# A change to a kernel

A Trainium2 kernel in Tile. Each change is traced through the code before it is run; then its result is given, and at the end why.

## The inputs

From the reference program:

~~~python
D_MODEL = 2048
BATCH = 1
SEQ = 256
DEPTH = 1
CTX_LEN = 256
GRID_W = 64
HEAD_DIM = 64
N_Q_HEADS = D_MODEL // (2 * HEAD_DIM)
N_KV_HEADS = N_Q_HEADS // 4
ATTN_WIDTH = N_Q_HEADS * HEAD_DIM
KV_WIDTH = N_KV_HEADS * HEAD_DIM
POOL_WINDOWS = (2, 4, 8, 16)
POOL_GROUPS = len(POOL_WINDOWS)
POOL_WIDTH = D_MODEL - ATTN_WIDTH
POOL_GROUP_DIM = POOL_WIDTH // POOL_GROUPS
MIX_WIDTH = ATTN_WIDTH + POOL_WIDTH
IN_WIDTH = ATTN_WIDTH + 2 * KV_WIDTH + POOL_WIDTH
D_FF = 4 * D_MODEL
WINDOW = 128
BLOCK = 128
ROPE_BASE = 10000.0
N_MOD = 6
EPS = 1e-6
NEG_INF = -1e30
HEAD_DIM_2 = 128
N_HEADS = 4
BRANCH_WIDTH = N_HEADS * HEAD_DIM_2
N_BRANCHES = 4
DIFF_DIM = HEAD_DIM_2 // 2
IDX_HEADS = 16
IDX_DIM = 64
TOPK_MAX = 256
DILATED_CONFIGS = ((128, 1), (512, 4), (2048, 16))
N_BUCKETS = 32
MAX_DISTANCE = 2048
BLOCK_Q = 128
RMS_EPS = 1e-6
N_BIAS_HEADS = 3 * N_HEADS
QKV_COLS = 3 * BRANCH_WIDTH
IN_OFFSETS = tuple(int(o) for o in np.cumsum(IN_SIZES)[:-1])
def setup_inputs(seed=0):
    out = dict(first_inputs(seed))
    for name, value in second_inputs(seed + 1).items():
        if name != "x":
            out[name + "_2"] = value
    return out
def setup_inputs(seed=0):
    import zlib
    import numpy as np
    out = dict(_drawn_inputs(seed))
    spreads = {}
    factors = {'ctx': 2.785,
     'norm_attn_w': 8.0,
     'norm_mlp_w': 4.705,
     'attn_sink': 8.0,
     'diff_lq1_2': 200.0,
     'diff_lk1_2': 6.645,
     'diff_lq2_2': 45.368,
     'diff_lk2_2': 14.811,
     'diff_subln_w_2': 4.587}
    for name, (base, spread) in spreads.items():
        noise = np.random.default_rng([zlib.crc32(name.encode()), seed]).standard_normal(out[name].shape)
        drawn = base * np.exp(spread * noise) if base else spread * noise
        out[name] = jnp.asarray(drawn.astype(out[name].dtype))
    for name, factor in factors.items():
        out[name] = (out[name] * factor).astype(out[name].dtype)
    return out
~~~

## The kernel

This version passes the check below. Parts that the changes do not touch are left out, as marked.

~~~python
from collections import deque
from contextlib import ExitStack
import concourse.bass as bass
import concourse.tile as tile
from concourse import mybir
from concourse._compat import with_exitstack
FP32 = mybir.dt.float32
F32R = mybir.dt.float32r
AF = mybir.ActivationFunctionType
OP = mybir.AluOpType
AX = mybir.AxisListType
PSUM = bass.MemoryType.PSUM
# ... lines 13 to 28 left out
def two_blocks_kernel(ctx: ExitStack, tc: tile.TileContext, I, out: bass.AP):
    nc = tc.nc
    ctx.enter_context(tc.manual_schedule())
    V, S, G, PE = nc.vector, nc.scalar, nc.gpsimd, nc.tensor
    const = ctx.enter_context(tc.tile_pool(name="const", bufs=1))
    raw_p = ctx.enter_context(tc.tile_pool(name="raw", bufs=RAW))
    w_p = ctx.enter_context(tc.tile_pool(name="w", bufs=5))
# ... lines 36 to 38 left out
    ps_p = ctx.enter_context(tc.tile_pool(name="ps", bufs=1, space=PSUM))
    banks = {"acc": 4, "ada": 1, "b": 3}
    def bank(shape, name="bk", tag="b"):
        return ps_p.tile(shape, FP32, tag=tag, name=name, bufs=banks[tag])
    def xtile(tag, dt=F32R, shape=(128, 4, 256)):
        return xr.tile(list(shape), dt, tag=tag, name="x" + tag)
    def act(out_, in_, func=AF.Copy, **kw):
        S.activation(out=out_, in_=in_, func=func, **kw)
    def sub_lo(lo, full, hi):
        V.tensor_tensor(out=lo, in0=full, in1=hi.bitcast(FP32), op=OP.subtract)
    def bc(ap, shape):
        return ap.to_broadcast(shape)
    hp, lp, cq = deque(), deque(), deque()
    ctx_on = [False]
    def step(q):
        while q:
# ... lines 55 to 61 left out
    def beside(w):
        due[0] += w
        while due[0] >= 1:
            due[0] -= 1
            step(lp)
    def tick():
        if not step(hp) and ctx_on[0]:
            step(cq)
        beside(lp_rate[0])
    def drain(q):
        while step(q):
# ... lines 73 to 75 left out
    AHEAD = 3
# ... lines 77 to 86 left out
            w_units.append((i, h))
        return i
    def add_direct(kind, key, k, src):
        i = len(items)
        items.append((kind, key, k, src))
        units.append((i, 0))
        return i
    def issue():
        i = state["issued"]
        if i >= len(items):
            return
        if items[i][1] is None:
            raws[i] = ahead_of(i)
            state["issued"] += 1
            return issue()
        if i < extra["until"] and extra["live"] < RAW_EXTRA:
            extra["live"] += 1
            from_extra.add(i)
            r = extra["pool"].tile([128, 2048], FP32, tag="raw", name="raw", bufs=RAW_EXTRA)
        elif extra["main"] < RAW:
            extra["main"] += 1
            r = raw_p.tile([128, 2048], FP32, tag="raw", name="raw")
        else:
            return
        state["issued"] += 1
        it = items[i]
        if i in with_issue:
            with_issue.pop(i)()
        if it[0] == "w":
            _, parts, kt, n = it
            v = r[:, 0:kt * n].rearrange("p (k n) -> p k n", k=kt)
            for src, c0, c1 in parts:
                nc.sync.dma_start(v[:, :, c0:c1], src.rearrange("(k p) n -> p k n", p=128))
            raws[i] = v
        elif it[0] == "ak":
            raws[i] = r[:, 0:4 * it[3].shape[1]].rearrange("p (k n) -> p k n", k=4)
            nc.sync.dma_start(raws[i], it[3].rearrange("(k p) n -> p k n", p=128))
        else:
            raws[i] = r.rearrange("p (k n) -> p k n", k=4)
            nc.sync.dma_start(r, it[3])
    def prep():
        if state["up"] >= len(units):
            return
        i, h = units[state["up"]]
        state["up"] += 1
        it = items[i]
        while i not in raws:
            issue()
        r = raws[i]
        if it[0] == "w":
            _, parts, kt, n = it
            kh = kt // 2
            wh = w_p.tile([128, kh, n], F32R, tag="wh", name="wh")
            wl = w_p.tile([128, kh, n], F32R, tag="wl", name="wl")
            src = r[h] if parts is None else r[:, h * kh:(h + 1) * kh, :]
            act(wh, src)
            sub_lo(wl, src, wh)
            wtiles[i, h] = (wh, wl)
            state["uw"] += 1
            done = h == 1
        elif it[0] == "av":
            _, key, k, _ = it
            rf = r.rearrange("p k n -> p (k n)")
            c = cst[:, k, 0:1]
            if not g_part:
                g_part.append(extra["pool"].tile([128, 2048], FP32, tag="raw", name="g_part", bufs=RAW_EXTRA))
                V.tensor_scalar(g_part[0], rf, c, None, op0=OP.mult)
            else:
                for h_ in range(2):
                    s_ = slice(1024 * h_, 1024 * h_ + 1024)
                    V.scalar_tensor_tensor(out=g_part[0][:, s_], in0=rf[:, s_], scalar=c, in1=g_part[0][:, s_],
                                           op0=OP.mult, op1=OP.add)
            done = True
        else:
            kind, key, k, _ = it
            n_k = 4 if kind == "ak" else FILL if key == ("g", 5) else 16
            n = r.shape[2]
            if k == 0:
                accs[key] = bank([128, n], "adab", "ada")
            for j in range(4):
# ... lines 167 to 173 stand in the diff
        if done:
            raws.pop(i)
            if it[1] is None:
                return
            extra["live" if i in from_extra else "main"] -= 1
            issue()
    w_used = [0]
    def next_kind():
        return items[units[state["up"]][0]][0] if state["up"] < len(units) else None
    def ahead(n=AHEAD):
        while n and state["uw"] < min(w_used[0] + AHEAD, len(w_units)) and not (
                state["hold"] is not None and state["up"] >= state["hold"] and next_kind() != "w"):
            prep()
            n -= 1
    def take(i, h, n=AHEAD):
        w_used[0] += 1
        while (i, h) not in wtiles:
            prep()
        ahead(n)
        return wtiles.pop((i, h))
    def mm3(acc, xs, wh, wl, first, last):
        hi, lo = xs
        PE.matmul(out=acc, lhsT=hi, rhs=wh, start=first, stop=False)
        PE.matmul(out=acc, lhsT=hi, rhs=wl, start=False, stop=False)
        PE.matmul(out=acc, lhsT=lo, rhs=wh, start=False, stop=last)
    def use_item(i, k0, klast, pairs, ticks=True):
        kt = items[i][2]
        kh = kt // 2
        for h in range(2):
            wh, wl = take(i, h)
            for j in range(kh):
                k = k0 + h * kh + j
                for acc, lhs in pairs:
                    mm3(acc, lhs(k), wh[:, j], wl[:, j], k == 0, k == klast)
            if ticks:
                tick()
    def new_acc(n=512):
        return bank([128, n], "acc", "acc")
    def block(idx, lhs, n=512):
        a = [new_acc(n) for _ in range(2)]
        pairs = [(a[t], (lambda k, t=t: lhs(k, t))) for t in range(2)]
        k = 0
        total = sum(items[i][2] for i in idx)
        for i in idx:
            use_item(i, k, total - 1, pairs)
            k += items[i][2]
        return a
    def pair(order, lhs, before=None):
        acc = [[new_acc() for _ in range(2)] for _ in range(2)]
        n = max(g for _, g, _ in order)
        for e, g, i in order:
            if before:
                before(g)
            use_item(i, 4 * g, 4 * n + 3, [(acc[e][t], (lambda k, t=t: lhs(k, t))) for t in range(2)])
        return acc
    def lhs_of(hi, lo):
        def f(k, t):
            s = slice(t * 128, (t + 1) * 128)
            return hi[k // 4][:, k % 4, s], lo[k // 4][:, k % 4, s]
        return f
    def w_block(w, r0, c0, kts=16, n=512):
        return [add_w("w", [(w[r0 + 512 * g:r0 + 512 * (g + 1), c0:c0 + n], 0, n)], 4, n) for g in range(kts // 4)]
    w_ada, w_in, w_out = I["w_ada"][0], I["w_in"][0], I["w_out"][0]
    w_up, w_down = I["w_mlp_up"][0], I["w_mlp_down"][0]
    w_in2, w_out2 = I["w_in_2"][0], I["w_out_2"][0]
    w_br = I["w_branch_2"][0]
    COLS = {"q0": 0, "q1": 512, "kv": 1024, "u0": 1536, "u1": 2048}
    win_blk = {}
    GROUPS = ((0, 2), (2, 2), (4, 4), (8, 4), (12, 4))
    LAST = len(GROUPS) - 1
    def ada_k(chunk, g, k):
        k0, n = GROUPS[g]
        c = chunk * D + k0 * 128
        add_direct("ak", ("col", chunk, g), k, w_ada[512 * k:512 * (k + 1), c:c + n * 128])
    ada_q, KINDS = deque(), []
    for key, chunk in (("g", 2), ("mod", 4), ("mod", 3)):
        for k in range(16):
            ada_q.append(((key, chunk), k, w_ada[128 * k:128 * (k + 1), chunk * D:(chunk + 1) * D]))
    def ada_n(n):
        for _ in range(n):
# ... lines 254 to 260 left out
    for g, (k0, n) in enumerate(GROUPS):
        nxt = [(c, g + 1, k) for c in range(2) for k in range(4)] if g < LAST else []
        for nm in IN_ORDER[g]:
            win_blk[nm, g] = add_w("w", [(w_in[128 * k0:128 * (k0 + n), COLS[nm]:COLS[nm] + 512], 0, 512)], n, 512)
            for _ in range(2):
# ... lines 266 to 282 left out
    up_blk, down_blk, fill_unit = {}, {}, []
# ... lines 284 to 291 left out
    for c in range(4):
        for n in range(4):
            up_blk[c, n] = []
            for e, g in BOTH if c + n == 0 else [] if c == 0 and n == 1 else [(0, g) for g in range(4)]:
                up_blk[c, n].append((e, g, wtile(w_up, 512 * g, c * 2048 + (n + e) * 512)))
# ... lines 297 to 308 left out
    for nm, c0, nb in (("dsa", DSA0, 3), ("sm", 0, 0), ("idx", IDXQ0, 2), ("fox", FOX0, 3), ("diff", DIFF0, 3),
# ... lines 310 to 329 left out
    b1 = b1_stack.enter_context(tc.tile_pool(name="b1", bufs=2, reuse_waits="tile"))
# ... lines 331 to 333 left out
    crows = b1.tile([32, 128], FP32, name="crows", bufs=1)
    rows_of(crows, 0, "c", 16)
    rows_of(crows, 16, "c_ctx", 16)
    extra.update(pool=b1, until=up_blk[1, 0][0][2])
    for _ in range(2):
# ... lines 339 to 349 left out
    c1 = b1.tile([128, C1_N], FP32, name="c1", bufs=1)
    vrows = b1.tile([72, 128], FP32, name="vrows", bufs=1)
    brows = b1.tile([96, 128], FP32, name="brows", bufs=1)
# ... lines 353 to 361 left out
    for _ in range(RAW + RAW_EXTRA - 2):
        issue()
    sink = b1.tile([128, 8, 2, 2], FP32, name="sink", bufs=1)
    a = I["attn_sink"]
    sink1 = b1.tile([128, 16], FP32, name="sink1", bufs=1)
    G.dma_start(sink1, bass.AP(tensor=a.tensor, offset=a.offset, ap=[[0, 128], [1, 16]]))
    gb = {}
    def gate_bias(chunk):
        gb[chunk] = b1.tile([128, 512], FP32, tag="gb", name="gb", bufs=1)
# ... lines 371 to 379 left out
    warm = b1.tile([128, 1], FP32, name="warm", bufs=1)
# ... lines 381 to 383 left out
    sg = b1.tile([128, 32], FP32, name="sg", bufs=1)
    act(sg, bk, AF.Sigmoid)
    cst = b1.tile([128, 16, 32], FP32, name="cst", bufs=1)
    G.memset(cst, 0.0)
    V.tensor_tensor(out=cst[:, :, 0:2].rearrange("p k c -> p c k"), in0=bk.rearrange("p (c k) -> p c k", c=2),
                    in1=sg.rearrange("p (c k) -> p c k", c=2), op=OP.mult)
# ... lines 390 to 397 left out
        V.tensor_copy(out=vt, in_=bk[:, 0, 0:72])
        V.tensor_copy(out=bt, in_=bk[:, 1, 0:96])
        V.tensor_tensor(out=fnw2c, in0=fnw, in1=nw2, op=OP.mult)
    gate_bias(2)
    identr = b1.tile([128, 128], F32R, name="identr", bufs=1)
    V.tensor_copy(out=identr, in_=ident)
    maskr = b1.tile([128, 2, 128], F32R, name="maskr", bufs=1)
    mask = b1.tile([128, 2, 128], FP32, tag="p", name="mask")
    G.dma_start(mask, I["mask"])
    V.tensor_copy(out=maskr, in_=mask)
    sink8 = b1.tile([128, 8, 2, 2], FP32, name="sink8", bufs=1)
    V.tensor_copy(out=sink, in_=bc(sink1.rearrange("p (a e) -> p a e", e=2)[:, :, None, :], [128, 8, 2, 2]))
    V.tensor_scalar(sink8, sink, 8.0, None, op0=OP.mult)
# ... lines 411 to 415 left out
    def squares(x2d, ss_col, pool, j=None):
        if j is None:
            j = pool.tile([128, 512], FP32, tag="rm", name="junk")
# ... lines 419 to 421 left out
    def first_norm(src, t, i):
        for q in range(4):
            squares(src[:, t, q * 512:(q + 1) * 512], ss0[:, i, q:q + 1], b1)
        V.tensor_reduce(out=sum0[:, i:i + 1], in_=ss0[:, i], axis=AX.X, op=OP.add)
# ... lines 426 to 435 left out
    shm_col = const.tile([128, 16], FP32, name="shm_col")
# ... lines 437 to 439 left out
        act(hi, src, scale=sc)
        V.scalar_tensor_tensor(out=lo, in0=src, scalar=sc, in1=hi.bitcast(FP32), op0=OP.mult, op1=OP.subtract)
    def affine(src, hi, lo, pr, k0, sc, sh):
        v = b1.tile([128, 2, 256], FP32, tag="v", name="v")
        for j in range(2):
            k = k0 + 2 * pr + j
            act(v[:, j], src[:, j], AF.Identity, scale=sc[:, k:k + 1], bias=sh[:, k:k + 1])
        act(hi[:, 2 * pr:2 * pr + 2], v)
        sub_lo(lo[:, 2 * pr:2 * pr + 2], v, hi[:, 2 * pr:2 * pr + 2])
    cq.append(ctx_norm())
    def first_cols(rows, chunk, g):
        if chunk == 0:
            colbs[g] = bank([128, 2, 4, 2], "colb")
        hp.append(first_cols_post(rows, chunk, g, colbs[g]))
        if chunk == 1:
            hp.append(h_group(g, 0))
            cq.append(h_group(g, 1))
    def first_cols_post(rows, chunk, g, colb):
        k0, n = GROUPS[g]
        for m in range(n):
            PE.matmul(out=colb[:, chunk, m, :], lhsT=rows[:, m * 128:(m + 1) * 128], rhs=c1[:, C1_SEL:C1_SEL + 2],
                      start=True, stop=True)
        s = slice(k0, k0 + n)
# ... lines 463 to 470 left out
    def mod_cols(rows, chunk):
        bk = bank([128, 4, 4], "colr")
        for m in range(4):
            PE.matmul(out=bk[:, m, :], lhsT=rows[:, m * 128:(m + 1) * 128], rhs=ident[:, 0:128:32], start=True, stop=True)
        dst = shm_col if chunk == 3 else scm_col
        V.tensor_tensor(out=dst.rearrange("p (j m) -> p m j", j=4), in0=bk,
                        in1=bt[:, 16 * chunk:16 * chunk + 16].rearrange("p (j m) -> p m j", j=4), op=OP.add)
# ... lines 478 to 482 left out
    after_item["mod"] = lambda rows, chunk: hp.append(mod_cols(rows, chunk))
    def g_done(rows, chunk):
        g_rows[chunk] = rows
        if chunk == 2:
            V.tensor_tensor(out=gb[2], in0=rows, in1=gb[2], op=OP.add)
            g_rows[2] = gb[2]
    after_item["g"] = g_done
    def h_group(g, w):
        src, dst, tag = ((xn, hx, "X"), (cn, hc, "R"))[w]
        k0, n = GROUPS[g]
        hi, lo = xtile(tag), xtile(tag)
        for pr in range(n // 2):
            bk = bank([128, 2, 256])
            for j in range(2):
                k = k0 + 2 * pr + j
                for t in range(2):
                    PE.transpose(bk[:, j, t * 128:(t + 1) * 128], src[:, t, k * 128:(k + 1) * 128], ident)
            affine(bk, hi, lo, pr, k0, sc_col[:, :, w], sh_col[:, :, w])
            dst += [(hi[:, 2 * pr + j], lo[:, 2 * pr + j]) for j in range(2)]
            yield
    proj = {}
    def emit_until(i):
        while units[state["up"]][0] < i:
            prep()
    def in_block(nm, g, more=False):
# ... lines 508 to 511 left out
        for h in range(2):
            wh, wl = take(i, h)
            for iw, w in enumerate(who):
                while len(w) < k0 + n:
                    assert step((hp, cq)[iw])
                if h == 0:
                    a += [new_acc() for _ in range(2)]
                    keys += [(("kvc" if iw else nm), t) for t in range(2)]
                for j in range(n // 2):
                    for t in range(2):
                        s = slice(t * 128, (t + 1) * 128)
                        k = h * n // 2 + j
                        hi, lo = w[k0 + k]
                        mm3(a[2 * iw + t], (hi[:, s], lo[:, s]), wh[:, j], wl[:, j], k == 0, k == n - 1)
                        if more:
                            tick()
                    tick()
        for (nm_, t), ac in zip(keys, a):
            if nm_ not in proj:
                proj[nm_] = xtile("R" if nm_ in ("kv", "kvc") else "X", FP32, (128, 2, 512))
# ... lines 532 to 537 left out
    drain(hp)
    emit_until(win_blk["q0", 0])
    for _ in range(2):
        prep()
    while len(hx) < 2:
        step(hp)
# ... lines 544 to 550 left out
    def rope(ps, nh, t, tag):
        m = b1.tile([128, 512], FP32, tag="rm", name="rm")[:, 0:nh * 64]
# ... lines 553 to 559 left out
        V.tensor_tensor(out=p3, in0=p3, in1=bc(cos[t][:, None, :], [128, nh, 64]), op=OP.mult)
        yield
        for a in range(nh // 4):
            r = b1.tile([128, 4, 2, 64], FP32, tag=tag, name="dup")
            hs = slice(4 * a, 4 * a + 4)
# ... lines 565 to 574 left out
    def k_post(j):
# ... lines 576 to 578 left out
        else:
            kr = b1.tile([128, 4, 2, 64], FP32, tag="p", name="dup")
# ... lines 581 to 583 left out
        for _ in range(LAGK):
# ... lines 585 to 588 left out
        s = slice(j * 128, (j + 1) * 128)
        for a in range(2):
            act(KH[a][:, :, s], bk[:, 2 * a:2 * a + 2])
            sub_lo(KL[a][:, :, s], bk[:, 2 * a:2 * a + 2], KH[a][:, :, s])
        yield
    def q_post(qb, t):
        s = slice(t * 128, (t + 1) * 128)
        rs = []
        for r in rope(proj[f"q{qb}"][:, t], 8, t, "pt"):
            rs.append(r)
            yield
        for _ in range(LAG):
            yield
        for a, r in enumerate(rs[-2:]):
# ... lines 603 to 607 left out
            sub_lo(q[64:128], bk[64:128], q[64:128])
# ... lines 609 to 611 left out
    def pool(a):
        un = proj[f"u{a}"]
        pm, pw = (xtile("X", FP32, (128, 2, 2, 256)) for _ in range(2))
# ... lines 615 to 617 left out
        mx_hi[2 + a], mx_lo[2 + a] = xtile("RX"[a]), xtile("RX"[a])
        pts = []
        for g in range(2):
# ... lines 621 to 625 left out
            pt = b1.tile([128, 2, 256], FP32, tag="p", name="pt")
# ... lines 627 to 642 left out
    for _ in range(2):
        KH.append(xtile("R", shape=(128, 2, 512)))
        KL.append(xtile("R", shape=(128, 2, 512)))
    for j in (2, 0, 3, 1):
        hp.append(k_post(j))
    vn = [proj[nm][:, t, 256:512] for nm in ("kv", "kvc") for t in range(2)]
    for a in range(2):
        in_block(f"u{a}", LAST, True)
        hp.append(pool(a))
    in_block("q0", LAST, True)
    QS.append(nat.tile([128, 16, 256], F32R, tag="n2", name="QS"))
    for t in range(2):
        hp.append(q_post(0, t))
    in_block("q1", LAST, True)
    while "pool" not in done:
        step(hp)
    lp.extend(hp)
    hp.clear()
    for t in range(2):
        lp.append(q_post(1, t))
    negm = b1.tile([128, 32], FP32, name="negm", bufs=1)
    psum_ = b1.tile([128, 32], FP32, name="psum_", bufs=1)
    esk = b1.tile([128, 32], FP32, name="esk", bufs=1)
    rcp = b1.tile([128, 32], FP32, name="rcp", bufs=1)
    sinkf, sink8f = (e.rearrange("p a t e -> p (a t e)") for e in (sink, sink8))
    def attn1():
        sb, pb, ob, fin = {}, {}, {}, []
        for u in range(32 + 4):
            if u < 32:
# ... lines 672 to 679 left out
                mx = b1.tile([128, 1], FP32, tag="mx", name="mx")
                V.tensor_reduce(out=mx, in_=s, axis=AX.X, op=OP.max)
                V.tensor_scalar(negm[:, u:u + 1], mx, sink8f[:, u:u + 1], -0.125, op0=OP.max, op1=OP.mult)
                p = b1.tile([128, 512], FP32, tag="p", name="p")
# ... lines 684 to 688 left out
            if 0 <= w < 32 and w % 2 == 1:
# ... lines 690 to 698 left out
                if t == 1:
                    c = slice(w - 3, w + 1)
# ... lines 701 to 704 left out
                    rw = b1.tile([128, 2, 2, 64], FP32, tag="v", name="rw")
                    V.tensor_copy(out=rw, in_=bc(rcp[:, c].rearrange("p (t e) -> p t e", t=2)[:, :, :, None], [128, 2, 2, 64]))
                    o = b1.tile([128, 2, 128], FP32, tag="v", name="o")
# ... lines 708 to 710 left out
            if 0 <= u - 1 < 32:
# ... lines 712 to 715 left out
                pt = b1.tile([128, 4, 128], FP32, tag="pt", name="pt")
# ... lines 717 to 722 left out
            if fin and fin[0][3] < u:
                pair_, rw, o, _ = fin.pop()
# ... lines 725 to 728 left out
                if pair_ % 4 == 0:
                    mx_hi[pair_ // 4], mx_lo[pair_ // 4] = xtile("X"), xtile("X")
                hi, lo = (e[pair_ // 4][:, pair_ % 4] for e in (mx_hi, mx_lo))
                o = o.rearrange("p t n -> p (t n)")
                act(hi, o)
                sub_lo(lo, o, hi)
                yield
    def g_row(chunk, n):
        bk = bank([128, 512], "grow")
        PE.matmul(out=bk, lhsT=bc(ident[:, 32 * n:32 * n + 1], [128, 128]), rhs=g_rows[chunk], start=True, stop=chunk == 2)
        if chunk == 5:
            PE.matmul(out=bk, lhsT=ones, rhs=g_part[0][:, n * 512:(n + 1) * 512], start=False, stop=True)
        g = b1.tile([128, 512], FP32, tag="rm", name="g")
        act(g, bk)
        return g
    fm = lhs_of(mx_hi, mx_lo)
    ss1 = const.tile([128, 2, 4], FP32, name="ss1")
    def add_gated(a, n, square):
        g = g_row(2, n)
        for t in range(2):
            o = b1.tile([128, 512], FP32, tag="rm", name="o")
            xs = x1[:, t, n * 512:(n + 1) * 512]
            V.tensor_tensor(out=o, in0=a[t], in1=g, op=OP.mult)
            V.tensor_tensor(out=xs, in0=xs, in1=o, op=OP.add)
            if square:
                squares(xs, ss1[:, t, n:n + 1], b1)
    lp.append(attn1())
    state["hold"] = 0
    for n in range(4):
        a = [new_acc() for _ in range(2)]
        for g in (2, 3):
            i = wo_blk[n, g]
            for h in range(2):
                wh, wl = take(i, h, 0)
                for j in range(2):
                    k = 4 * g + 2 * h + j
                    ahead(1)
                    for t in range(2):
                        mm3(a[t], fm(k, t), wh[:, j], wl[:, j], k == 8, k == 15)
                        beside(LP1)
                    if next_kind() == "an" and items[units[state["up"]][0]][0] == "an":
                        prep()
                        beside(LP1 * 1.4)
            while next_kind() == "an":
                prep()
                beside(LP1 * 1.4)
            ahead()
        add_gated(a, n, False)
        del a
    while not done["scores"]:
        step(lp)
    state["hold"] = fill_unit[0]
    xTs = []
    def x1_t(n):
        xt = xtile("R", FP32)
        xTs.append(xt)
        yield
        for pr in range(2):
            bk = bank([128, 2, 256])
            for j in range(2):
                for t in range(2):
                    c = n * 512 + (2 * pr + j) * 128
                    PE.transpose(bk[:, j, t * 128:(t + 1) * 128], x1[:, t, c:c + 128], ident)
            for j in range(2):
                k = 4 * n + 2 * pr + j
                act(xt[:, 2 * pr + j], bk[:, j], scale=scm_col[:, k:k + 1])
            yield
    for n in (0, 2):
        acc = [[new_acc() for _ in range(2)] for _ in range(2)]
        for g in (0, 1):
            if g:
                drain(lp)
            for e in range(2):
                use_item(wo_blk[n + e, g], 4 * g, 7, [(acc[e][t], (lambda k, t=t: fm(k, t))) for t in range(2)])
                if g:
                    add_gated(acc[e], n + e, True)
                    hp.append(x1_t(n + e))
    sum1 = const.tile([128, 2], FP32, name="sum1")
    V.tensor_reduce(out=sum1, in_=ss1, axis=AX.X, op=OP.add)
    rs1 = rstd_of(sum1, 2, "rs1")
    while next_kind() == "an":
        prep()
# ... lines 811 to 847 stand in the diff
            for j in range(2):
                for t in range(2):
                    PE.transpose(bk[:, j, t * 128:(t + 1) * 128], rs[t][:, (2 * pr + j) * 128:(2 * pr + j + 1) * 128], ident)
            v = b1.tile([128, 2, 256], FP32, tag="v", name="v")
            act(v, bk, AF.Square)
            V.tensor_copy(out=hi[:, 2 * pr:2 * pr + 2], in_=v)
            sub_lo(lo[:, 2 * pr:2 * pr + 2], v, hi[:, 2 * pr:2 * pr + 2])
            yield
    def x2_group(n):
        hi, lo = xtile("X"), xtile("X")
        yield
        for pr in range(2):
            bk = bank([128, 2, 256])
            for j in range(2):
                k = 4 * n + 2 * pr + j
                for t in range(2):
                    PE.transpose(bk[:, j, t * 128:(t + 1) * 128], x1[:, t, k * 128:(k + 1) * 128], ident)
            for j in range(2):
                scaled(bk[:, j], hi[:, 2 * pr + j], lo[:, 2 * pr + j], fnw2c[:, 4 * n + 2 * pr + j:4 * n + 2 * pr + j + 1])
            if pr:
                x2_hi.append(hi)
                x2_lo.append(lo)
            yield
    relb = const.tile([32, 12], FP32, name="relb")
    dist_row = dram.tile([12, 383], FP32, name="dist_row")
    dist_bias = dram.tile([12, 128, 383], FP32, name="dist_bias")
    def dist_tables():
        G.dma_start(relb, I["rel_bias_2"])
        hot, vec = (b1.tile([128, 512], FP32, tag="rm", name=nm) for nm in ("hot", "vec"))
        G.dma_start(hot[0:32, 0:384], I["bucket_hot"])
        G.dma_start(vec[0:12, 0:384], I["dist_mask"])
        for _ in range(8):
            yield
        bk = bank([128, 384], "bias")
        PE.matmul(out=bk[0:12, :], lhsT=relb, rhs=hot[0:32, 0:384], start=True, stop=True)
        vec = vec[0:12, 0:384]
        V.tensor_tensor(out=vec, in0=bk[0:12, :], in1=vec, op=OP.add)
        for _ in range(2):
            yield
        G.dma_start(dist_row, vec[:, 0:383])
        yield
    def repeat(h):
        def f():
            nc.sync.dma_start(dist_bias[h], bass.AP(tensor=dist_row.tensor, offset=dist_row.offset + h * 383, ap=[[0, 128], [1, 383]]))
# ... lines 892 to 898 stand in the diff
            V.tensor_tensor(out=gb[5], in0=g_rows[5], in1=gb[5], op=OP.add)
            g_rows[5] = gb[5]
        h_hi, h_lo = [], []
# ... lines 902 to 917 stand in the diff
            if c == 3:
                g = g_row(5, n)
            for t in range(2):
                m = macc[:, t, n * 512:(n + 1) * 512]
                if c == 0:
                    act(m, a[t])
                elif c < 3:
                    V.tensor_tensor(out=m, in0=a[t], in1=m, op=OP.add)
                else:
                    xs = x1[:, t, n * 512:(n + 1) * 512]
                    V.tensor_tensor(out=m, in0=a[t], in1=m, op=OP.add)
                    V.tensor_tensor(out=m, in0=m, in1=g, op=OP.mult)
                    V.tensor_tensor(out=xs, in0=xs, in1=m, op=OP.add)
                    squares(xs, ss2[:, t, n:n + 1], b1)
            if c == 3:
                hp.append(x2_group(n))
    x2 = x1
    r12 = const.tile([128, 2], FP32, name="r12")
    nr12 = r12
    b1_stack.close()
    b2_stack = ctx.enter_context(ExitStack())
    b2 = b2_stack.enter_context(tc.tile_pool(name="b2", bufs=2, reuse_waits="tile"))
    for h in range(2):
        narrow.append(b2.tile([128, 8, 84], FP32, tag="T", name="narrow"))
        for c0, n, at in ((IDXK0, 80, 0), (FOXF0, 4, 80)):
            G.dma_start(narrow[h][:, :, at:at + n], w_in2[1024 * h:1024 * h + 1024, c0:c0 + n].rearrange("(k p) n -> p k n", p=128))
    def wt(shape, name="w"):
        return b2.tile(list(shape), FP32, tag="w", name=name, bufs=6)
    def row_piece(r, vec, q):
        G.dma_start(r, bass.AP(tensor=vec.tensor, offset=vec.offset + q * 512, ap=[[0, 128], [1, 512]]))
        return r
    sum2 = const.tile([128, 2], FP32, name="sum2")
    V.tensor_reduce(out=sum2, in_=ss2, axis=AX.X, op=OP.add)
    rs2 = rstd_of(sum2, 2, "rs2")
    rows2 = [row_piece(wt([128, 512], "row"), I["final_norm_w"], q) for q in range(4)]
    def x2_finish():
        parts = [(t, q) for q in range(4) for t in range(2)]
        for i in range(len(parts) + 1):
            if i:
                t, q = parts[i - 1]
                squares(x2[:, t, q * 512:(q + 1) * 512], ss1[:, t, q:q + 1], b2, wt([128, 512], "junk"))
            if i < len(parts):
                t, q = parts[i]
                xs = x2[:, t, q * 512:(q + 1) * 512]
                V.scalar_tensor_tensor(out=xs, in0=xs, scalar=rs2[:, t:t + 1], in1=rows2[q], op0=OP.mult, op1=OP.mult)
            yield
        V.tensor_reduce(out=sum1, in_=ss1, axis=AX.X, op=OP.add)
        rs3 = rstd_of(sum1, 2, "rs3")
        V.tensor_tensor(out=r12, in0=rs2, in1=rs3, op=OP.mult)
        yield
    hp.append(x2_finish())
    c2 = b2.tile([128, C2_N], FP32, name="c2", bufs=1)
    G.dma_start(c2, I["c2"])
    tri, allones = c2[:, C2_TRI:C2_TRI + 128], c2[:, C2_TRI + 128:C2_TRI + 256]
    trirow = c2[:, C2_TRI:C2_TRI + 256]
    sw8 = b2.tile([128, 128], FP32, name="sw8", bufs=1)
    a = I["diff_subln_w_2"]
    G.dma_start(sw8, bass.AP(tensor=a.tensor, offset=a.offset, ap=[[0, 128], [1, 128]]))
    lqk = b2.tile([128, 4, 64], FP32, name="lqk", bufs=1)
    for i, nm in enumerate(("diff_lq1_2", "diff_lk1_2", "diff_lq2_2", "diff_lk2_2")):
        a = I[nm]
        G.dma_start(lqk[:, i], bass.AP(tensor=a.tensor, offset=a.offset, ap=[[0, 128], [1, 64]]))
    fb = b2.tile([128, 4], FP32, name="fb", bufs=1)
    a = I["fox_b_f_2"]
    G.dma_start(fb, bass.AP(tensor=a.tensor, offset=a.offset, ap=[[0, 128], [1, 4]]))
    lam = b2.tile([128, 4], FP32, name="lam", bufs=1)
    def tables():
        V.tensor_scalar(sw8, sw8, 1.0 - (0.8 - 0.6), None, op0=OP.mult)
        for i in range(2):
            pr = b2.tile([128, 64], FP32, tag="lp", name="lp", bufs=1)
            V.scalar_tensor_tensor(out=pr, in0=lqk[:, 2 * i], scalar=1.0, in1=lqk[:, 2 * i + 1], op0=OP.mult, op1=OP.mult,
                                   accum_out=lam[:, i:i + 1])
        act(lam[:, 0:2], lam[:, 0:2], AF.Exp)
        V.tensor_tensor(out=lam[:, 2:3], in0=lam[:, 0:1], in1=lam[:, 1:2], op=OP.subtract)
        V.tensor_scalar(lam[:, 3:4], lam[:, 2:3], 0.8 - 0.6, None, op0=OP.add)
        yield
    hp.append(tables())
    def bias_tile(h0):
        t = b2.tile([128, 4, 256], FP32, tag="T", name="T")
        G.dma_start(t, bass.AP(tensor=dist_bias.tensor, offset=dist_bias.offset + h0 * 128 * 383 + 127,
                               ap=[[382, 128], [128 * 383, 4], [1, 256]]))
        return t
    f2 = lhs_of(x2_hi, x2_lo)
    QT, KT, VN, done = {}, {}, {}, {}
    def ensure(*names):
        for nm in names:
            while nm not in done:
                assert step(lp), nm
    def qk_post(nats, dst):
        yield
        for pr in range(2):
            bk = bank([128, 2, 256])
            for j in range(2):
                for t in range(2):
                    c = (2 * pr + j) * 128
                    PE.transpose(bk[:, j, t * 128:(t + 1) * 128], nats[t][:, c:c + 128], ident)
            if pr:
# ... lines 1015 to 1018 left out
    def proj_t(idx, a=None, names=()):
        a = a or block(idx, f2)
# ... lines 1021 to 1027 left out
        dst = xtile("R", FP32)
        hp.append(qk_post(nats, dst))
        return dst
    ready = []
    def drain_r12():
        if not ready:
            drain(hp)
            ready.append(1)
    def proj_v(idx, *names):
        a = block(idx, f2)
        ensure(*names)
        dst = xtile("R", FP32, (128, 2, 512))
# ... lines 1040 to 1042 left out
    def have_x2(g):
        while len(x2_hi) <= g:
            assert step(hp)
# ... lines 1046 to 1052 left out
    def raw_scores(nm, u, part=None):
        t, hs, nk = UNITS[u]
        p = slice(0, 128) if part is None else slice(64 * part, 64 * part + 64)
        s = bank([128, len(hs), nk], "s")
        for i, h in enumerate(hs):
# ... lines 1058 to 1060 left out
    def biased(s, u, scale, bias):
# ... lines 1062 to 1064 left out
        b = b[:, hs[0]:hs[-1] + 1, b.shape[2] - nk:]
        V.scalar_tensor_tensor(out=L, in0=s, scalar=scale, in1=b, op0=OP.mult, op1=OP.add)
        return L
    def tops(L, nh):
        st = b2.tile([128, 3, 4], FP32, tag="st", name="st", bufs=8)
        V.tensor_reduce(out=st[:, 0, 0:nh], in_=L, axis=AX.X, op=OP.max)
# ... lines 1071 to 1089 left out
    def times_v(nm, pt, u):
# ... lines 1091 to 1093 left out
        for i, h in enumerate(hs):
# ... lines 1095 to 1101 left out
    def pipelined(stages, n=3):
        live = {}
        for i in range(n + len(stages) - 1):
            for k, f in enumerate(stages):
# ... lines 1106 to 1123 left out
    def dsa(qi, ki, w4):
        drain(hp)
        bias = bias_tile(0)
        keep = []
        for t in range(2):
            nk = 128 * (t + 1)
            sc = b2.tile([128, 256], FP32, tag="sc", name="sc")
            for pp in range(4):
                bks = [bank([128, 2, 256]) for _ in range(2)]
                for i in range(2):
                    p = 2 * pp + i
                    for e in range(2):
                        r = slice(64 * e, 64 * e + 64)
# ... lines 1137 to 1139 left out
                for e in range(2):
                    r = wt([128, 2, 256], "rel")
                    act(r[:, :, 0:nk], bks[e][:, :, 0:nk], AF.Relu, scale=0.125)
# ... lines 1143 to 1158 left out
        def first(u, _):
# ... lines 1160 to 1163 left out
        yield from pipelined((first, exps, turned("dsa"), store(0)))
        done["dsa"] = 1
    def fox(f_nat):
        drain(hp)
        f = b2.tile([128, 5, 8], FP32, name="f", bufs=1)
        x, u, s, s2, ls = (f[:, i] for i in range(5))
        V.tensor_tensor(out=x.rearrange("p (t h) -> p t h", t=2), in0=f_nat, in1=bc(fb[:, None, :], [128, 2, 4]), op=OP.add)
        V.tensor_scalar(u, x, -1.0, None, op0=OP.mult)
        V.tensor_tensor(out=u, in0=u, in1=x, op=OP.max)
        act(u, u, AF.Exp, scale=-1.0)
        V.tensor_scalar(x, x, 0.0, None, op0=OP.min)
        V.tensor_scalar(s, u, 2.0, None, op0=OP.add)
        V.reciprocal(out=s, in_=s)
        V.tensor_tensor(out=s, in0=s, in1=u, op=OP.mult)
        V.tensor_tensor(out=s2, in0=s, in1=s, op=OP.mult)
# ... lines 1179 to 1183 left out
        V.scalar_tensor_tensor(out=ls, in0=ls, scalar=-2.0, in1=s, op0=OP.mult, op1=OP.mult)
        V.tensor_tensor(out=ls, in0=ls, in1=x, op=OP.add)
        lb = [wt([128, 4, 128], "lb") for _ in range(2)]
# ... lines 1187 to 1192 left out
        PE.matmul(out=bk[:, 0], lhsT=tri, rhs=ls[:, 0:4], start=True, stop=True)
        PE.matmul(out=bk[:, 1], lhsT=allones, rhs=ls[:, 0:4], start=True, stop=False)
        PE.matmul(out=bk[:, 1], lhsT=tri, rhs=ls[:, 4:8], start=False, stop=True)
        V.tensor_copy(out=cq, in_=bk)
# ... lines 1197 to 1209 left out
        V.tensor_tensor(out=a0, in0=a0, in1=bc(c2[:, None, C2_CAUSAL + 128:C2_CAUSAL + 256], [128, 4, 128]), op=OP.add)
        V.tensor_tensor(out=a1, in0=a1, in1=bc(c2[:, None, C2_CAUSAL:C2_CAUSAL + 256], [128, 4, 256]), op=OP.add)
        yield
        def first(u, _):
            return tops(biased(raw_scores("fox", u), u, SC, (a0, a1)), len(UNITS[u][1]))
        yield from pipelined((first, exps, turned("fox"), store(1)))
        done["fox"] = 1
    def diff():
        drain(hp)
# ... lines 1219 to 1221 left out
        def first(u, _):
# ... lines 1223 to 1264 left out
        def last(u, x):
            nh = len(UNITS[u][1])
            o, st = x
            rs = rstd_of(st[:, 0, 0:nh], nh, "rsd", 128)
            ov = out_view(2, u)
            for i in range(nh):
                V.scalar_tensor_tensor(out=ov[:, i], in0=o[:, i], scalar=rs[:, i:i + 1], in1=sw8, op0=OP.mult, op1=OP.mult)
        yield from pipelined((first, second, third, fourth, fifth, sixth, seventh, eighth, last))
        done["diff"] = 1
    def dil():
        drain(hp)
        bias = bias_tile(8)
        def first(u, _):
            return tops(biased(raw_scores("dil", u), u, SC, bias), len(UNITS[u][1]))
        def third(u, x):
# ... lines 1280 to 1283 left out
            V.tensor_reduce(out=st[:, 2, 0:nh], in_=L, axis=AX.X, op=OP.add)
            return x
        yield from pipelined((first, exps, third, turned("dil"), store(3)))
# ... lines 1287 to 1292 left out
    for h in range(2):
        wh, wl = take(in2["sm"][0], h)
        for j in range(8):
            k = 8 * h + j
            hi, lo = x2_hi[k // 4][:, k % 4, :], x2_lo[k // 4][:, k % 4, :]
            PE.matmul(out=a[0:84, :], lhsT=wh[:, j], rhs=hi, start=k == 0, stop=False)
            PE.matmul(out=a[0:84, :], lhsT=wl[:, j], rhs=hi, start=False, stop=False)
            PE.matmul(out=a[0:84, :], lhsT=wh[:, j], rhs=lo, start=False, stop=k == 15)
        tick()
# ... lines 1302 to 1320 left out
    hp.append(ki_post())
    qi = [proj_t(in2["idx", j]) for j in range(2)]
# ... lines 1323 to 1335 left out
    def split_t(src_of, hi, lo, pr):
        bk = bank([128, 2, 256])
        for j in range(2):
            for t in range(2):
                PE.transpose(bk[:, j, t * 128:(t + 1) * 128], src_of(2 * pr + j, t), ident)
        act(hi[:, 2 * pr:2 * pr + 2], bk)
        sub_lo(lo[:, 2 * pr:2 * pr + 2], bk, hi[:, 2 * pr:2 * pr + 2])
    def t_post(src, hi, lo):
        yield
        for pr in range(2):
            split_t(lambda k, t: src[t][:, k * 128:(k + 1) * 128], hi, lo, pr)
            yield
    for b, nm in enumerate(("dsa", "fox", "diff", "dil")):
        a = block(in2["z", b], f2)
# ... lines 1350 to 1359 left out
        hi, lo = xtile("R"), xtile("R")
        y_hi.append(hi)
        y_lo.append(lo)
        hp.append(t_post(ys, hi, lo))
    merged = nat.tile([128, 2, D], FP32, tag="n2", name="merged")
    a = block(in2["gate", 0, 0], f2)
    for t in range(2):
        act(merged[:, t, 0:512], a[t], AF.Sigmoid, scale=r12[:, t:t + 1])
    drain(hp)
    b2_stack.close()
    b3 = ctx.enter_context(tc.tile_pool(name="b3", bufs=2, reuse_waits="tile"))
    fy = [lhs_of([y_hi[b]], [y_lo[b]]) for b in range(4)]
    m_hi, m_lo = [], []
    for n in range(4):
        for b in range(4):
            gs = [merged[:, t, 0:512] for t in range(2)] if n + b == 0 else []
            a = block(in2["gate", b, n], f2) if n + b else ()
# ... lines 1377 to 1380 left out
            a = block(br_blk[b, n], fy[b])
# ... lines 1382 to 1388 left out
        if n < 3:
            hi, lo = (b3.tile([128, 4, 256], F32R, tag="M", name="M", bufs=6) for _ in range(2))
        else:
            hi, lo = xtile("X"), xtile("X")
        m_hi.append(hi)
        m_lo.append(lo)
        hp.append(t_post([merged[:, t, n * 512:(n + 1) * 512] for t in range(2)], hi, lo))
    w_row = []
    for q in range(4):
        w_row.append(row_piece(b3.tile([128, 512], FP32, tag="row", name="row", bufs=4), I["final_norm_w_2"], q))
    fo = lhs_of(m_hi, m_lo)
    def finish(a, n, t):
        xs = x2[:, t, n * 512:(n + 1) * 512]
        V.tensor_tensor(out=xs, in0=a[t], in1=xs, op=OP.add)
# ... lines 1403 to 1405 left out
    def leave(t):
        V.tensor_reduce(out=sum2[:, t:t + 1], in_=ss2[:, t], axis=AX.X, op=OP.add)
        r = rstd_of(sum2[:, t:t + 1], 1, "rs4")
        xs = x2[:, t, 3 * 512:]
        V.tensor_tensor(out=xs, in0=xs, in1=w_row[3], op=OP.mult)
        for q in range(4):
            s = slice(q * 512, (q + 1) * 512)
# ... lines 1413 to 1417 left out
    for n in range(3):
        if n == 0:
            both = pair(wo2_blk[0], fo)
        a = both[n] if n < 2 else block(wo2_blk[1], fo)
        for t in range(2):
            finish(a, n, t)
    a = [new_acc() for _ in range(2)]
    idx = wo2_blk[2]
    for g in range(3):
        use_item(idx[g], 4 * g, 15, [(a[t], (lambda k, t=t: fo(k, t))) for t in range(2)])
    halves = [take(idx[3], h) for h in range(2)]
    for t in range(2):
        for h, (wh, wl) in enumerate(halves):
            for j in range(2):
                k = 12 + 2 * h + j
                mm3(a[t], fo(k, t), wh[:, j], wl[:, j], False, k == 15)
# ... lines 1434 to 1440 left out
def _constants():
# ... lines 1442 to 1450 left out
    for t in range(2):
        tok = i + 128 * t
        for half, pos in enumerate((tok // 64, tok % 64)):
# ... lines 1454 to 1462 left out
    for g, w in enumerate((2, 4, 8, 16)):
        lo, hi = np.clip(t - w // 2, 0, 256), np.clip(t - w // 2 + w, 0, 256)
# ... lines 1465 to 1480 left out
def kernel(**inputs):
# ... lines 1482 to 1488 left out
    for name, a in [(n, inputs[n]) for n in _INS] + list(_constants().items()):
        a = _np.ascontiguousarray(a)
        arrays[f"in_{name}_dram"] = a
        args[name] = nc.dram_tensor(f"in_{name}_dram", a.shape, _mybir.dt.from_np(a.dtype), kind="ExternalInput").ap()
    outs = []
    for i, (shape, dtype) in enumerate(_OUTS):
        dt = _mybir.dt.from_np(_np.dtype(dtype))
        outs.append(nc.dram_tensor(f"out_{i}_dram", shape, dt, kind="ExternalOutput").ap())
# ... lines 1497 to 1501 left out
~~~

## The check

Each version is built for the chip and then run in the instruction-level simulator with its race detector on. The run must end, and the outputs must be finite and agree with the reference within bounds. A version can fail by a data race, a semaphore race, a deadlock, NaN or inf, wrong values, a read of memory that it has not written, or a refusal by the build. The simulator fills memory that was never written with NaN and refuses most reads of bytes that still belong to an earlier tile. Tile gives a tile its slot at its first write; tiles of one tag take their slots in the order in which the code first writes them, while other ready work may be reordered; a deadlock over slots is found when the kernel is built.

## Change 1, to the kernel above

~~~diff
--- before.py
+++ after.py
@@ -167,7 +167,7 @@
                 PE.matmul(out=accs[key][32 * j:32 * j + 32, :], lhsT=cst[:, 4 * k + j if kind == "ak" else k, :],
                           rhs=r[:, j, :], start=k == 0, stop=k == n_k - 1)
             if k == n_k - 1:
-                rows = b1.tile([128, 512], FP32, tag="rows", name="rows", bufs=2)[:, 0:n]
+                rows = b1.tile([128, 512], FP32, tag="rows", name="rows", bufs=1)[:, 0:n]
                 act(rows, accs.pop(key))
                 after_item[key[0]](rows, *key[1:])
             done = True
@@ -811,37 +811,65 @@
     state["hold"] = None
     drain(hp)
     gate_bias(5)
-    hm_hi, hm_lo = [], []
+    hm = []
     rsb = bank([128, 256], "rsb")
     for t in range(2):
         dg = b1.tile([128, 128], FP32, tag="v", name="dg")
         V.tensor_scalar(dg, ident, rs1[:, t:t + 1], None, op0=OP.mult)
         PE.matmul(out=rsb[:, t * 128:(t + 1) * 128], lhsT=ones, rhs=dg, start=True, stop=True)
     def hm_group(n):
-        hi, lo = xtile("X"), xtile("X")
         for pr in range(2):
+            x = xtile("X", shape=(128, 2, 2, 256))
             y = xTs[n][:, 2 * pr:2 * pr + 2]
             V.tensor_tensor(out=y, in0=y, in1=bc(rsb[:, None, :], [128, 2, 256]), op=OP.mult)
             for j in range(2):
                 k = 4 * n + 2 * pr + j
-                h = hi[:, 2 * pr + j]
+                h = x[:, j, 0]
                 act(h, y[:, j], AF.Identity, bias=shm_col[:, k:k + 1])
-                V.scalar_tensor_tensor(out=lo[:, 2 * pr + j], in0=y[:, j], scalar=shm_col[:, k:k + 1],
+                V.scalar_tensor_tensor(out=x[:, j, 1], in0=y[:, j], scalar=shm_col[:, k:k + 1],
                                        in1=h.bitcast(FP32), op0=OP.add, op1=OP.subtract)
-            if pr:
-                hm_hi.append(hi)
-                hm_lo.append(lo)
+            hm.append(x)
             yield
             if n > 1:
                 yield
     def have_hm(g):
-        while len(hm_hi) <= g:
+        while len(hm) <= 2 * g + 1:
             assert step(hp)
     for n in range(4):
         hp.append(hm_group(n))
     macc = nat.tile([128, 2, D], FP32, tag="n2", name="macc")
     ss2 = const.tile([128, 2, 4], FP32, name="ss2")
     x2_hi, x2_lo = [], []
+    def turned_post(us, hi, lo):
+        for pr, u in enumerate(us):
+            v = b1.tile([128, 2, 256], FP32, tag="v", name="v")
+            V.scalar_tensor_tensor(out=v, in0=u, scalar=0.0, in1=u, op0=OP.max, op1=OP.mult)
+            act(hi[:, 2 * pr:2 * pr + 2], v)
+            yield
+            sub_lo(lo[:, 2 * pr:2 * pr + 2], v, hi[:, 2 * pr:2 * pr + 2])
+            yield
+    def turned_block(idx, hi, lo):
+        a = [new_acc() for _ in range(4)]
+        us = []
+        for q, i in enumerate(idx):
+            ws = [take(i, h) for h in range(2)]
+            for m in range(4):
+                s = slice(128 * m, 128 * m + 128)
+                for k in range(4 * q, 4 * q + 4):
+                    wh, wl = ws[k // 2 % 2]
+                    x = hm[k // 2][:, k % 2]
+                    first = [(a[m], wh, x.rearrange("p e t -> p (e t)")), (a[m][:, 0:256], wl, x[:, 0])]
+                    for n, (to, w, x_) in enumerate(reversed(first) if k == 15 else first):
+                        PE.matmul(out=to, lhsT=w[:, k % 2, s], rhs=x_, start=k + n == 0, stop=k == 15 and n == 1)
+                if q == 3:
+                    if m % 2 == 0:
+                        us.append(b1.tile([128, 2, 256], FP32, tag="p", name="u"))
+                    t = b1.tile([128, 256], FP32, tag="t", name="t")
+                    act(t, a[m][:, 256:512])
+                    V.tensor_tensor(out=us[-1][:, m % 2], in0=a[m][:, 0:256], in1=t, op=OP.add)
+                if m % 2:
+                    tick()
+        hp.append(turned_post(us, hi, lo))
     def up_post(rs, hi, lo):
         for pr in range(2):
             bk = bank([128, 2, 256])
@@ -892,7 +920,9 @@
         return f
     for h in range(12):
         with_issue[down_blk[1, 0][0] + h] = repeat(h)
-    fh = lhs_of(hm_hi, hm_lo)
+    def fh(k, t):
+        s = slice(t * 128, (t + 1) * 128)
+        return hm[k // 2][:, k % 2, 0, s], hm[k // 2][:, k % 2, 1, s]
     for c in range(4):
         if c == 1:
             lp.append(dist_tables())
@@ -902,16 +932,18 @@
         for n in range(4):
             if c + n == 0:
                 both = pair(up_blk[c, n], fh, have_hm)
-            a = both[n] if c == 0 and n < 2 else block([i for _, _, i in up_blk[c, n]], fh)
-            rs = []
-            for t in range(2):
-                r = b1.tile([128, 512], FP32, tag="p", name="r")
-                act(r, a[t], AF.Relu)
-                rs.append(r)
             hi, lo = xtile("R"), xtile("R")
             h_hi.append(hi)
             h_lo.append(lo)
-            hp.append(up_post(rs, hi, lo))
+            if c == 0 and n < 2:
+                rs = []
+                for t in range(2):
+                    r = b1.tile([128, 512], FP32, tag=("p", "rm")[n], name="r")
+                    act(r, both[n][t], AF.Relu)
+                    rs.append(r)
+                hp.append(up_post(rs, hi, lo))
+            else:
+                turned_block([i for _, _, i in up_blk[c, n]], hi, lo)
         fd = lhs_of(h_hi, h_lo)
         for n in range(4):
             a = block(down_blk[c, n], fd)
~~~

### Trace

**Step 1, the hunks.**
- Hunk 1: `rows` in pool b1 goes from `bufs=2` to `bufs=1`.
- Hunk 2: the pair `hm_hi`/`hm_lo` becomes `hm`, eight X tiles of shape (128, 2, 2, 256). `turned_post` and `turned_block` are added, with four `acc` banks, tag `p` for `u`, a new tag `t`, and tag `v`.
- Hunk 3: `fh` reads `hm`.
- Hunk 4: `r` for n = 1 moves to tag `rm`. Blocks other than c = 0, n < 2 go through `turned_block`, and the R tiles are taken earlier.

**Step 2, space.** One `rows` slot is 512 × 4 = 2048 bytes, and one is given up. Tag `t` is [128, 256] FP32, 1024 bytes with the pool's two slots, so 2048 bytes come in. b1 does not grow. An X tile is 2·2·256·4 = 4096 bytes, as 4·256·4 was. No space question remains.

**Step 3, `hm` order.** Generators in `hp` run first in, first out, so `hm` fills as group 0 pr 0, group 0 pr 1, group 1 pr 0, and so on. Index k lies at `hm[k // 2][:, k % 2]`; k = 7 is group 1, pr 1, j = 1, which is `hm[3][:, 1]`. `while len(hm) <= 2 * g + 1` waits for 2, 4, 6, 8 tiles, so `fh` never indexes past what is written. Both halves, `x[:, j, 0]` and `x[:, j, 1]`, are written before `hm.append(x)`.

**Step 4, the arithmetic of `turned_block`.** For k = 0 the first matmul is `wh` against [hi | lo], 512 columns, with start. It clears and covers the whole 2 KiB bank. The second adds `wl`·hi on columns 0:256 with `k + n` = 1, so no start. For k = 7, both accumulate. For k = 15 the order is reversed: `wl` first, then the full-width one with stop. The sum of columns 0:256 and 256:512 is wh·hi + wl·hi + wh·lo, the same three products as `mm3`. The weight is `w[:, k % 2, s]` with `ws[k // 2 % 2]`: k = 4q..4q+3 gives halves 0, 0, 1, 1, matching kh = 2. The output has features on partitions, 256 tokens along the row, so `us[m // 2][:, m % 2]` is already what `hi[:, 2 * pr:2 * pr + 2]` wants. max(u, 0)·u is the square of Relu. Values agree.

**Step 5, operands and banks.** `V.tensor_tensor(... in0=a[m][:, 0:256], in1=t ...)` has one PSUM input; the Trainium skill's PSUM page allows VectorE only one. ScalarE reads the same bank in `act(t, a[m][:, 256:512])`, but the Vector add needs `t`, so the two reads are ordered. Other m use other banks. No collision.

**Step 6, weight slots.** Does taking two halves at once exceed five slots? Before units u and u+1, `ahead` fills up to `w_used + 3` = u+5 units, so u..u+4 live: five. At the next q, unit u+5 needs unit u's slot, and all readers of u are already in PE's stream. This fits exactly.

**Step 7, `p`, `rm`, `v` and R.** A turned block ticks twice per q, eight times. For n = 2 of c = 0, six ticks come before q = 3; `up_post` for n = 0 needs two and n = 1 two more, so the `p` slots have their readers issued before the first `u`. From then on `turned_post` needs four steps, within six ticks. For the down block, k = 12 is read at item 3, after six ticks, so `h_hi[3]` is written by then. `r` in `rm` for n = 1 has no rival before `dist_tables`. These close.

**Step 8, `rows`, first columns.** With one slot, the next `act(rows, accs.pop(key))` waits until every reader of the previous rows has run. The chunk-0 rows are read by `first_cols_post`, which is only queued in `hp`. In `emit_until(win_blk["q0", 0])` nothing steps `hp`; suppose chunk 1's write were emitted before chunk 0's reader. Is that a cycle? The PE matmul needs rows of chunk 0, `c1` and a `colb` bank, none produced by ScalarE work behind the stalled `act`. PE reaches it and frees the slot. In the later groups, ticks fall within three prepared weight halves. That is a stall, not a cycle.

**Step 9, `rows`, the mod chunks.** `after_item["mod"]` appends `mod_cols` to `hp`; its PE matmuls are the readers of the chunk-4 rows. Who steps `hp` after that? In the attention loop (`for n in range(4)` with g in (2, 3)) the code calls `take(i, h, 0)`, `ahead`, `prep` and `beside`, and `beside` does `step(lp)` only. No `tick` appears there. `hp` was emptied into `lp` just before. `hp` is next stepped in `use_item` of the following `for n in (0, 2)` loop.

`state["hold"] = 0` means that, within this loop, `ahead` does not pass on to direct items, and `an` items are prepared only by the explicit calls: one chance per j, 2·2·2 = 8 per n, plus the `while`. Four n give 32 slots, the count of the 16 items of mod 4 and the 16 of mod 3; the rows of g 2 must be done by the time `add_gated(a, n, False)` reads `g_rows[2]` at n = 0. The exact placement by `ada_n` stands in left-out lines.

**Step 10, following that case.** If mod 4 ends near n = 1 and mod 3 near n = 3, two rows are alive with both readers still in `hp`. The old two slots are exactly enough. With one, ScalarE stops at the mod 3 `act(rows, ...)` until `mod_cols` of chunk 4 has run on PE. Ahead of it in PE's order stand remaining attention matmuls and the w_out matmuls, which need weight splits and softmax results that ScalarE produces behind the stalled `act`. The g row copy `act(g, bk)` is behind it too, and the accumulators wait for it through `add_gated`. ScalarE waits for PE and PE for ScalarE. Unlike Step 8, the cycle is closed. It is avoided only if one of the two chunks ends outside this loop, where ticks step `hp`.

**Step 11, rows of g 5.** They are held until `gb[5]` is formed. No later key takes a `rows` tile among the printed lines, and the chunk-3 reader is issued by `drain(hp)` at the latest. This place adds nothing.

**Step 12, weighing.** The new block is sound in values, banks, weights and space. The exposed place is `bufs=1` on `rows` with two mod chunks finishing in a loop that never steps `hp`. The forecast is a cycle over the `rows` slot found at build; the remaining doubt is the hidden placement of the `ada_n` items.

Verdict before the run: it deadlocks (chance of passing: 42 in 100).

### Result

The version passed the check. It also gave the right result on a Trainium2 chip.

## Why change 1 passed

A near version deadlocked:

~~~text
DeadlockException: Deadlock detected!
Tile raw_4085 (needed by I-4086, InstDMACopy from kernel.py::119) is waiting for a slot of tag 'raw' (without tag= or offset=, a tile's tag is its name) of pool 'raw' (bufs=3); all of that tag's slots are held by raw_3885, raw_3925, raw_3965.
Tile r_4071 (needed by I-4072, InstActivation from kernel.py::46) is waiting for a slot of tag 'p' of pool 'b1' (bufs=2); all of that tag's slots are held by r_4065, r_4067.
[cut]
~~~

From that version to this one:

~~~diff
--- before.py
+++ after.py
@@ -939,5 +939,5 @@
                 rs = []
                 for t in range(2):
-                    r = b1.tile([128, 512], FP32, tag="p", name="r")
+                    r = b1.tile([128, 512], FP32, tag=("p", "rm")[n], name="r")
                     act(r, both[n][t], AF.Relu)
                     rs.append(r)
~~~

The tightest place is the hand-over from `pair` to the first `turned_block` (c = 0, n = 2). `pair` fills all four `acc` banks, and `a = [new_acc() for _ in range(4)]` wants all four again. Two are freed by the `act(r, both[0][t], AF.Relu)` copies, the other two only by those of n = 1.

In the near version all four `r` share tag `p`, with two slots. The message shows it: `r_4071`, the first n = 1 copy, waits for `p`, held by `r_4065` and `r_4067`, the two n = 0 copies. The numbers between `r_4067` and `r_4071` are one activation and the two R tiles of n = 1. Those slots are freed by the transposes of `up_post` for n = 0. Its pr 0 is stepped at the first tick, after m = 1; its pr 1 at the second, after m = 3. But the matmuls of m = 2 and 3 precede pr 1 on PE and need the banks of `both[1]`. The cycle closes; the `raw` wait is likely weight preparation stuck behind it.

`tag=("p", "rm")[n]` gives n = 1 its own two slots, so all four banks empty at once.

The old kernel also kept all four in `p`, but its `block` took only two banks and ticked after each weight half.

The deciding rule, a slot is reusable only after its readers have run, comes from the message and the build.

The trace in hindsight. Step 12 went wrong: "The forecast is a cycle over the `rows` slot found at build". Step 10 holds only under its own "If mod 4 ends near n = 1 and mod 3 near n = 3", and the forecast took it as given that both mod chunks end inside the attention loop. The 32 preparation chances of Step 9 prove no such thing: each is taken only when the next item is of kind `an`, and where `ada_n` places those items is not printed. Step 9 is also wrong that `an` items are prepared "only by the explicit calls": the `while (i, h) not in wtiles` in `take` prepares whatever stands in front of its weight. Besides the `while next_kind() == "an"` inside the loop, the printed code has another such `while` after `rs1`, just before `drain(hp)`; `shm_col` is first needed in `hm_group`, later still. The chunk-4 reader must go out earlier, at the latest in the ticks of the `for n in (0, 2)` loop, ahead of `x1_t`, which reads `scm_col`. The run shows no closed cycle over `rows`.

Step 7 dismissed the decisive line with "`r` in `rm` for n = 1 has no rival before `dist_tables`". It counted steps against `p` but never asked which `acc` banks m = 2 and 3 reuse, nor why the tag was altered. Counting four banks in `pair`, four in `turned_block` and the first tick after m = 1 shows the need for it.

To carry over. When a block begins to take more PSUM banks at once, check that every earlier bank can be emptied without a slot whose reader is emitted only after the new block's own matmuls. Follow a retagged tile to the bank its copy frees.
